# A change to a kernel

A Trainium2 kernel in raw Bass for eight cores. Each change is traced through the code before it is run; then its result is given, and at the end why.

## The inputs

From the reference program:

~~~python
D_MODEL = 1024
BATCH = 8
SEQ = 4096
DEPTH = 2
SSD_EXPAND = 2
SSD_D_INNER = SSD_EXPAND * D_MODEL
SSD_HEAD_DIM = 64
SSD_N_HEADS = SSD_D_INNER // SSD_HEAD_DIM
SSD_N_GROUPS = 8
SSD_HEADS_PER_GROUP = SSD_N_HEADS // SSD_N_GROUPS
SSD_D_STATE = 128
SSD_CONV_WIDTH = 4
SSD_CHUNK = 128
SSD_CONV_DIM = SSD_D_INNER + 2 * SSD_N_GROUPS * SSD_D_STATE
SSD_IN_DIM = SSD_D_INNER + SSD_CONV_DIM + SSD_N_HEADS
ATTN_HEAD_DIM = 64
ATTN_N_Q_HEADS = D_MODEL // ATTN_HEAD_DIM
ATTN_N_KV_HEADS = 4
ATTN_REP = ATTN_N_Q_HEADS // ATTN_N_KV_HEADS
ATTN_WINDOW = 128
ATTN_QKV_DIM = (ATTN_N_Q_HEADS + 2 * ATTN_N_KV_HEADS) * ATTN_HEAD_DIM
D_FF = 4 * D_MODEL
N_MIXERS = 2
N_SSD_LAYERS = (DEPTH + 1) // 2
N_ATTN_LAYERS = DEPTH // 2
NORM_EPS = 1e-6
def setup_inputs(seed: int = 0) -> dict:
    key = jax.random.key(seed)
    ks = jax.random.split(key, 24)
    f32 = jnp.float32
    def normal(k, shape, scale):
        return jax.random.normal(k, shape, f32) * scale
    def gain(k, shape):
        return 1.0 + 0.05 * jax.random.normal(k, shape, f32)
    x = jax.random.normal(ks[0], (BATCH, SEQ, D_MODEL), f32)
    ssd_w_in = normal(ks[1], (N_SSD_LAYERS, D_MODEL, SSD_IN_DIM), D_MODEL ** -0.5)
    ssd_conv_w = normal(ks[2], (N_SSD_LAYERS, SSD_CONV_WIDTH, SSD_CONV_DIM), SSD_CONV_WIDTH ** -0.5)
    ssd_conv_b = normal(ks[3], (N_SSD_LAYERS, SSD_CONV_DIM), 0.02)
    dt0 = jnp.exp(jax.random.uniform(ks[4], (N_SSD_LAYERS, SSD_N_HEADS), f32,
                                     math.log(1e-3), math.log(1e-1)))
    ssd_dt_bias = dt0 + jnp.log(-jnp.expm1(-dt0))
    ssd_a_log = jnp.log(jax.random.uniform(ks[5], (N_SSD_LAYERS, SSD_N_HEADS), f32, 1.0, 16.0))
    ssd_d = gain(ks[6], (N_SSD_LAYERS, SSD_N_HEADS))
    ssd_norm_w = gain(ks[7], (N_SSD_LAYERS, SSD_D_INNER))
    ssd_w_out = normal(ks[8], (N_SSD_LAYERS, SSD_D_INNER, D_MODEL), SSD_D_INNER ** -0.5)
    attn_w_qkv = normal(ks[9], (N_ATTN_LAYERS, D_MODEL, ATTN_QKV_DIM), D_MODEL ** -0.5)
    attn_b_qkv = normal(ks[10], (N_ATTN_LAYERS, ATTN_QKV_DIM), 0.02)
    attn_sinks = normal(ks[11], (N_ATTN_LAYERS, ATTN_N_Q_HEADS), 1.0)
    attn_w_o = normal(ks[12], (N_ATTN_LAYERS, ATTN_N_Q_HEADS * ATTN_HEAD_DIM, D_MODEL),
                      (ATTN_N_Q_HEADS * ATTN_HEAD_DIM) ** -0.5)
    attn_b_o = normal(ks[13], (N_ATTN_LAYERS, D_MODEL), 0.02)
    mlp_w_up = normal(ks[14], (DEPTH, D_MODEL, D_FF), D_MODEL ** -0.5)
    mlp_w_down = normal(ks[15], (DEPTH, D_FF, D_MODEL), D_FF ** -0.5)
    mix_pre_norm = gain(ks[16], (DEPTH, D_MODEL))
    mix_post_norm = gain(ks[17], (DEPTH, D_MODEL))
    ffn_pre_norm = gain(ks[18], (DEPTH, D_MODEL))
    ffn_post_norm = gain(ks[19], (DEPTH, D_MODEL))
    return {
        "x": x,
        "ssd_w_in": ssd_w_in, "ssd_conv_w": ssd_conv_w, "ssd_conv_b": ssd_conv_b,
        "ssd_dt_bias": ssd_dt_bias, "ssd_a_log": ssd_a_log, "ssd_d": ssd_d,
        "ssd_norm_w": ssd_norm_w, "ssd_w_out": ssd_w_out,
        "attn_w_qkv": attn_w_qkv, "attn_b_qkv": attn_b_qkv, "attn_sinks": attn_sinks,
        "attn_w_o": attn_w_o, "attn_b_o": attn_b_o,
        "mlp_w_up": mlp_w_up, "mlp_w_down": mlp_w_down,
        "mix_pre_norm": mix_pre_norm, "mix_post_norm": mix_post_norm,
        "ffn_pre_norm": ffn_pre_norm, "ffn_post_norm": ffn_post_norm,
    }
~~~

## The kernel

This version passes the check below. Parts that the changes do not touch are left out, as marked.

~~~python
import numpy as np
from contextlib import ExitStack
import concourse.bass as bass
import concourse.mybir as mybir
from concourse.bass_utils import run_bass_kernel_spmd
F32, BF16 = mybir.dt.float32, mybir.dt.bfloat16
AF = mybir.ActivationFunctionType
ALU = mybir.AluOpType
AX = mybir.AxisListType
T = 512
NCH = 4
L = 4096
NT = L // T
# ... lines 14 to 16 left out
NITEM = 2 * NT
# ... lines 18 to 44 left out
    def inc(self, ins, key, by=1):
        self.n += by
        self.at[key] = self.n
        ins.then_inc(self.sem, by)
# ... lines 49 to 51 left out
    def wait_ge(self, sem, value):
        pass
# ... lines 54 to 69 left out
    def wait_ge(self, count, key):
        value = 0 if isinstance(self.e, Dry) else count.at[key]
        if value > self.seen.get(count, 0):
            self.seen[count] = value
            self.e.wait_ge(count.sem, value)
# ... lines 75 to 93 left out
def turns(*gens):
    gens = list(gens)
    while gens:
        for g in list(gens):
            try:
                step = next(g)
# ... lines 100 to 103 left out
def build():
# ... lines 105 to 120 left out
    cl_d = nc.dram_tensor("cum_l", [2, 3, 4, 32, 128], BF16, kind="Internal").ap()
    cr_d = nc.dram_tensor("cum_r", [2, 3, 32, T], BF16, kind="Internal").ap()
    with ExitStack() as es:
# ... lines 124 to 173 left out
        ynT = carve([16, T], BF16)
        zs = carve([NCH, 256], BF16)
        xraw = carve([4, T + 8], BF16)
        xcB = carve([3, T], BF16)
        xcC = [carve([T], BF16) for _ in range(2)]
        xbt = carve([NCH, 384], BF16)
        xdt, xw = carve([NCH, 256], BF16), carve([NCH, 256], BF16)
        DI = carve([4, 128], BF16)
        Eb = [carve([T], F32) for _ in range(2)]
        Gm = carve([T], F32)
        MT = carve([4, T], BF16)
        yi = [carve([512], F32) for _ in range(2)]
        yg = carve([NCH, 256], BF16)
        rhsG, lhsG = carve([4 * T], BF16), carve([4 * 128], BF16)
        dc = carve([T], F32)
        csp = carve([3, T], BF16)
        dt_t, cum_t, ecum, dte, ecl, clS = [carve([NCH, 32], F32) for _ in range(6)]
        diagc = carve([NCH, 32], F32)
# ... lines 192 to 196 left out
        Vt = carve([NCH + 1, 256], BF16)
        P4 = [carve([4, 256], BF16) for _ in range(2)]
        PT4 = [carve([1024], BF16) for _ in range(2)]
        ao = [carve([1024], BF16) for _ in range(2)]
# ... lines 201 to 209 left out
        wdt_in, matt_in, ind_in, bo_in = count("wdt_in"), count("matt_in"), count("ind_in"), count("bo_in")
# ... lines 211 to 217 left out
        cs_out = count("cs_out")
        cs_in = [count("cs_in%d" % i) for i in range(2)]
# ... lines 220 to 224 left out
        u_set, ut_set = count("u_set"), count("ut_set")
# ... lines 226 to 229 left out
        xdt_set, xw_set = count("xdt_set"), count("xw_set")
# ... lines 231 to 233 left out
        dt_act, dt_dve, tk_act, tk_dve = count("dt_act"), count("dt_dve"), count("tk_act"), count("tk_dve")
# ... lines 235 to 242 left out
        def units(lane):
            for k in range(NITEM):
                if lane == "A" and k < NT:
                    yield from range(U_SSD, U_SSD + 32)
                    for _ in range(2):
                        yield from range(U_OUT, U_OUT + 8)
                elif lane == "A":
                    yield from range(U_Q, U_Q + 6)
                    for _ in range(2):
                        yield from range(U_O, U_O + 4)
                else:
                    yield from range(U_UP[k // NT], U_UP[k // NT] + 16)
                    for _ in range(2):
                        yield from range(U_DN[k // NT], U_DN[k // NT] + 16)
# ... lines 257 to 265 left out
        def tensor_lanes(e, E):
# ... lines 267 to 276 left out
            def pre_chunk(key, c):
                bk = ps.take(E, "A", ("ut", key, c), (ut_set, (key, c))).bitcast(BF16)
# ... lines 279 to 287 left out
                    yield 3000
            def gemm(lane, job, freed_by, uT, w3, j):
                bk = ps.take(E, lane, job, freed_by)
# ... lines 291 to 297 stand in the diff
                        w3 = weights(lane, 2)
                        for kk in range(2):
                            for c in (2 * pr, 2 * pr + 1):
                                for half in range(2):
                                    if i == 0 and kk == 0:
                                        bk[c, half] = ps.take(E, lane, ("o", lane, item, c, half),
                                                              (post_set, (lane, item, c, half)))
                                        if extra:
# ... lines 306 to 309 left out
                                    m = e.matmul(bk[c, half], src[:, f, c * 128:(c + 1) * 128],
                                                 w3[:, kk, half * 512:(half + 1) * 512],
                                                 start=(f == 0 and not extra), stop=(f == 2 * nu - 1))
                        if i == nu - 1:
# ... lines 314 to 318 left out
                def src_ready(lane, item, f):
                    if lane == "B":
                        E.wait_ge(a_set, (item, f))
                    elif item < NT:
                        E.wait_ge(yt_set, (item, f // 2, f % 2))
                    else:
                        E.wait_ge(at_set, (item, NCH - 1))
# ... lines 326 to 330 left out
                        yield 3000
                for pr in range(2):
                    if pr == 0:
# ... lines 334 to 339 stand in the diff
                yield from post_tail(1)
            def ssd_a(t, g):
                w3 = weights("A", 8)
# ... lines 343 to 387 left out
                for c in range(NCH):
# ... lines 389 to 392 left out
                E.wait_ge(cs_in[g % 2], (t, g))
# ... lines 394 to 400 left out
            def ssd_b(t, g):
# ... lines 402 to 409 left out
                def intra(p):
                    bk = ps.take(E, "A", ("ya", t, g, p), (yi_set, (t, g, p, "sum")))
                    E.wait_ge(xdt_set, (t, g, p))
# ... lines 413 to 442 left out
                for _ in range(3):
                    yield 300
                bk = ps.take(E, "A", ("yt", t, g), (yt_set, (t, g, 1))).bitcast(BF16)
                for jj in range(2):
                    for c in range(NCH):
                        E.wait_ge(yn_set, (t, g, c))
                        m = e.transpose(bk[:, jj * 512 + c * 128:jj * 512 + (c + 1) * 128],
# ... lines 450 to 456 stand in the diff
                for f in range(8):
# ... lines 458 to 466 stand in the diff
                             start=True, stop=True)
                pe.inc(m, ("cl", t))
                bk = ps.take(E, "A", ("tk", t), (tk_dve, (t, "cum")))
                for c in range(NCH):
# ... lines 471 to 481 stand in the diff
                bk = [ps.take(E, "A", ("s", k, gi, i), (p_set, (k, gi, 2 * i + 1))) for i in range(2)]
                E.wait_ge(q_set, (k, 7))
                E.wait_ge(k_set, (k, 1))
# ... lines 485 to 534 left out
            def attention(k):
                E.wait_ge(ut_set, (("a", k), 3))
# ... lines 537 to 563 left out
                yield from project("A", k, aoT, 4, True)
            def lane_a():
                slot_of["A"] = 0
                E.wait_ge(cst_in, 0)
# ... lines 568 to 573 stand in the diff
            def lane_b():
                for m in range(NITEM):
                    slot_of["B"] = m + 1
                    E.wait_ge(ut_set, (("b", m), 3))
# ... lines 578 to 584 left out
                    yield from project("B", m, aT, 16, False)
            return lane_a(), lane_b()
        def scalar_lanes(e, E):
            njunk = [0]
            def square_sum(src, n, scale, accum, key):
# ... lines 590 to 593 left out
                sq_sum.inc(e.activation(junk[i % 2][:, 0:n], src, AF.Square, scale=scale, accum_out=accum), key)
# ... lines 595 to 602 left out
            def pre(k):
                key = ("a", k)
                for s in range(7):
                    if 1 <= s < 5:
# ... lines 607 to 613 stand in the diff
                        yield
                def pair(pr):
                    for _ in range(nu):
                        yield
                def post(pr):
                    E.wait_ge(pe, ("o", lane, item, pr))
                    for cc in range(2):
                        for half in range(2):
                            square_sum(ps.ap(("o", lane, item, 2 * pr + cc, half)), 512, 1.0 / 32.0,
                                       ssp[ln][:, cc, half:half + 1], (lane, item, 2 * pr + cc, half))
                    yield
                    for c in (2 * pr, 2 * pr + 1):
                        if lane == "A":
                            pre_chunk(("b", item), c, hbuf[c % 2], (post_set, (lane, item, c, 1)))
                        yield
                for pr in range(2):
                    if pr == 0:
# ... lines 631 to 636 stand in the diff
            def ssd_a(t, g):
                for j in range(4):
                    if j % 2 == 0:
                        E.wait_ge(pe, ("x", t, g, j))
                        xr_act.inc(e.activation(xraw[:, j, 3:3 + T], ps.ap(("x", t, g, j)), AF.Copy), (t, g, j))
                    yield
                for j in range(4):
                    E.wait_ge(pe, ("cv", t, g, j))
                    col = PC_CONVB + 4 * g + j
                    dst = xcB[:, j, :] if j < 3 else xcC[g % 2]
                    xc_set.inc(e.activation(dst, ps.ap(("cv", t, g, j)), AF.Silu, bias=pcols[:, col:col + 1]), (t, g, j))
                    yield
                for p in range(2):
                    E.wait_ge(pe, ("z", t, g, p))
                    if g or t:
                        E.wait_ge(yg_set, (t, g - 1, p) if g else (t - 1, 7, p))
                    z_set.inc(e.activation(zs[:, 2 * p:2 * p + 2, :], ps.ap(("z", t, g, p)).rearrange("p (c f) -> p c f", c=2),
                                           AF.Silu), (t, g, p))
                    yield
                for p in range(2):
                    if p == 0:
                        E.wait_ge(pe, ("tr", t, g, p))
                        if g or t:
                            E.wait_ge(xdt_set, (t, g - 1, 1) if g else (t - 1, 7, 1))
                        tb = ps.ap(("tr", t, g, p)).bitcast(BF16)
                        xb_act.inc(e.activation(xbt[:, 0:2, :], tb[:, 0:768].rearrange("p (c f) -> p c f", c=2), AF.Copy),
                                   (t, g, p))
                    yield
                yield
                for j in range(4):
                    E.wait_ge(pe, ("R", t, g, j))
                    if j >= 2:
                        E.wait_ge(mt_set, (t, g, j - 2))
                    elif g or t:
                        E.wait_ge(mt_set, (t, g - 1, j + 2) if g else (t - 1, 7, j + 2))
                    e_set.inc(e.activation(Eb[j % 2], ps.ap(("R", t, g, j)), AF.Exp), (t, g, j))
                    yield
# ... lines 674 to 680 left out
            def ssd_b(t, g):
# ... lines 682 to 704 left out
                tb = ps.ap(("yt", t, g)).bitcast(BF16)
                for jj in range(2):
                    col = PC_SNW + 2 * g + jj
# ... lines 708 to 714 stand in the diff
                dt_act.inc(e.activation(dc[0:64, :], ps.ap(("dt", t))[0:64, :], AF.Exp, bias=pcols[0:64, PC_DTB:PC_DTB + 1]),
                           (t, "exp"))
# ... lines 717 to 735 stand in the diff
                if gi >= 2 or k > NT:
                    E.wait_ge(pe, ("pt", k, gi - 2) if gi >= 2 else ("pt", k - 1, gi + 14))
                    E.wait_ge(rden_set, (k, gi - 2, "sum") if gi >= 2 else (k - 1, gi + 14, "sum"))
                for i in range(4):
                    p_set.inc(e.activation(P4[par][:, i, :], ps.ap(("s", k, gi, i // 2))[:, (i % 2) * 256:(i % 2) * 256 + 256],
                                           AF.Exp, bias=negm[par][:, i:i + 1], scale=0.125, accum_out=rsum[par][:, i:i + 1]),
                              (k, gi, i))
                esk_act.inc(e.activation(esk[par], esk[par], AF.Exp), (k, gi))
# ... lines 744 to 762 left out
            def attention(k):
# ... lines 764 to 778 left out
                yield from turns(groups(k), pre(k + 1) if k + 1 < NITEM else iter(()))
                yield from project("A", k, 4)
            def lane_a():
# ... lines 782 to 787 stand in the diff
                for m in range(NITEM):
                    for fc in range(32):
                        E.wait_ge(pe, ("up", m, fc))
# ... lines 791 to 794 left out
                    yield from project("B", m, 16)
# ... lines 796 to 801 left out
        def vector_lanes(e, E):
# ... lines 803 to 805 left out
            def ut_chunk(key, c, uT, norm):
                E.wait_ge(pe, ("ut", key, c))
                w = pcols[:, PC_NW + 8 * norm:PC_NW + 8 * norm + 8].unsqueeze(2).broadcast_to([128, 8, 128])
                ut_set.inc(e.tensor_tensor(uT[:, :, c * 128:(c + 1) * 128],
                                           ps.ap(("ut", key, c)).bitcast(BF16).rearrange("p (f t) -> p f t", f=8), w, ALU.mult),
                           (key, c))
            def pre(k):
                for s in range(7):
                    if 1 <= s < 5:
                        c = s - 1
                        E.wait_ge(h_in[c % 2], ("pre", k, c))
                        u_chunk(("a", k), c, hbuf[c % 2])
# ... lines 818 to 824 stand in the diff
                        yield
                def post_tail(pr):
                    for c in (2 * pr, 2 * pr + 1):
                        if lane == "A":
                            ut_chunk(("b", item), c, uTB, 1 if item < NT else 3)
                        yield
                def residual(pr, cc):
                    c = 2 * pr + cc
                    E.wait_ge(rsp_set, (lane, item, pr))
                    E.wait_ge(wp_in[ln], item // NT)
                    hb = hbuf[2 * ln + cc]
                    for half in range(2):
                        bk = ps.ap(("o", lane, item, c, half))
                        pn_mul.inc(e.scalar_tensor_tensor(bk, bk, rsp[ln][:, cc:cc + 1], wpost[ln][:, half * 512:(half + 1) * 512],
                                                          ALU.mult, ALU.mult), (lane, item, c, half))
                    E.wait_ge(h_in[2 * ln + cc], ("post", lane, item, c))
                    for half in range(2):
                        bk = ps.ap(("o", lane, item, c, half))
                        hs = hb[:, half * 512:(half + 1) * 512]
                        E.wait_ge(pn_mul, (lane, item, c, half))
                        post_set.inc(e.tensor_tensor(hs, bk, hs, ALU.add), (lane, item, c, half))
                for pr in range(2):
                    if pr == 0:
# ... lines 848 to 853 stand in the diff
                    yield
                    residual(pr, 1)
                    if lane == "A":
                        for c in (2 * pr, 2 * pr + 1):
                            u_chunk(("b", item), c, hbuf[c % 2])
                    yield
                yield from post_tail(1)
            def ssd_a(t, g):
# ... lines 862 to 881 left out
                for p in range(2):
                    if p == 1:
                        E.wait_ge(pe, ("tr", t, g, p))
                        if g or t:
                            E.wait_ge(xdt_set, prev + (1,))
# ... lines 887 to 892 left out
                g_set.inc(e.tensor_tensor(Gm.rearrange("p (c t) -> p c t", c=NCH),
                                          ps.ap(("G", t, g)).rearrange("p (c t) -> p c t", c=NCH),
                                          cst[:, C_MASK:C_MASK + 128].unsqueeze(1).broadcast_to([128, NCH, 128]), ALU.mult), (t, g))
# ... lines 896 to 917 left out
            def ssd_b(t, g):
# ... lines 919 to 952 left out
                yield
                E.wait_ge(rsg_set, (t, g))
                for c in range(NCH):
# ... lines 956 to 962 stand in the diff
                    E.wait_ge(yg_set, (t - 1, 7, 0))
                dt_dve.inc(e.tensor_scalar(atmp[32:64, :], dc[32:64, :], nA[32:64, 0:1], None, ALU.mult), (t, "a"))
                E.wait_ge(dt_dve, (t, "a"))
                for c in range(NCH):
                    cs = slice(c * 128, (c + 1) * 128)
                    m = e.tensor_tensor_scan(dc[32:64, cs], ones_f[32:64, :], atmp[32:64, cs], 0.0, ALU.mult, ALU.add)
                dt_dve.inc(m, (t, "cum"))
                E.wait_ge(dt_dve, (t, "cum"))
                dt_dve.inc(e.tensor_copy(csp[32:64, 0, :], dc[32:64, :]), (t, "hi"))
                E.wait_ge(dt_dve, (t, "hi"))
                dt_dve.inc(e.tensor_tensor(atmp[32:64, :], dc[32:64, :], csp[32:64, 0, :], ALU.subtract), (t, "r1"))
                E.wait_ge(dt_dve, (t, "r1"))
                dt_dve.inc(e.tensor_copy(csp[32:64, 1, :], atmp[32:64, :]), (t, "mid"))
                E.wait_ge(dt_dve, (t, "mid"))
                dt_dve.inc(e.tensor_tensor(atmp[32:64, :], atmp[32:64, :], csp[32:64, 1, :], ALU.subtract), (t, "r2"))
                E.wait_ge(dt_dve, (t, "r2"))
                dt_dve.inc(e.tensor_copy(csp[32:64, 2, :], atmp[32:64, :]), (t, "lo"))
                for c in range(NCH):
                    last = c * 128 + 127
                    m = e.tensor_scalar(diagc[32:64, c, :], cst[32:64, C_ID + 32:C_ID + 64], dc[32:64, last:last + 1], None,
# ... lines 983 to 992 stand in the diff
                tk_dve.inc(e.tensor_copy(dt_t, tb[:, :, 0:32]), (t, "dt"))
                tk_dve.inc(e.tensor_copy(cum_t, tb[:, :, 32:64]), (t, "cum"))
                E.wait_ge(tk_dve, (t, "cum"))
                tk_dve.inc(e.tensor_tensor(dte, clS, cum_t, ALU.subtract), (t, "dte"))
# ... lines 997 to 1007 stand in the diff
                if gi >= 2 or k > NT:
                    E.wait_ge(p_set, (k, gi - 2, 3) if gi >= 2 else (k - 1, gi + 14, 3))
                for i in range(2):
                    E.wait_ge(pe, ("s", k, gi, i))
                    mr_set.inc(e.reduce_max(mr[par][:, 2 * i:2 * i + 2],
                                            ps.ap(("s", k, gi, i)).rearrange("p (a b) -> p a b", a=2), AX.X), (k, gi, i))
                E.wait_ge(mr_set, (k, gi, 1))
                nm_set.inc(e.scalar_tensor_tensor(negm[par], mr[par], -0.125, nsink[:, gs], ALU.mult, ALU.min), (k, gi, "m"))
                E.wait_ge(nm_set, (k, gi, "m"))
                nm_set.inc(e.tensor_tensor(esk[par], negm[par], nsink[:, gs], ALU.subtract), (k, gi))
            def groups(k):
                row_max(k, 0)
                yield
                for gi in range(16):
                    par = gi % 2
# ... lines 1023 to 1026 left out
                    pt_set.inc(e.tensor_copy(PT4[par], ps.ap(("pt", k, gi)).bitcast(BF16)), (k, gi))
                    E.wait_ge(esk_act, (k, gi))
                    rden_set.inc(e.tensor_tensor(rden[par], esk[par], rsum[par], ALU.add), (k, gi, "sum"))
                    E.wait_ge(rden_set, (k, gi, "sum"))
                    rden_set.inc(e.reciprocal(rden[par], rden[par]), (k, gi))
# ... lines 1032 to 1037 left out
                    ao_set.inc(e.tensor_tensor(o, ps.ap(("pv", k, gi))[:, 0:256].rearrange("p (h d) -> p h d", h=4),
                                               rden[par].unsqueeze(2).broadcast_to([128, 4, 64]), ALU.mult), (k, gi))
# ... lines 1040 to 1042 left out
            def attention(k):
                if k == NT:
# ... lines 1045 to 1060 left out
                else:
# ... lines 1062 to 1066 left out
                    kv_dve.inc(e.tensor_copy(Vt[:, 0, :], Vt[:, NCH, :]), (k, "V0"))
                for _ in range(10):
# ... lines 1069 to 1077 left out
                yield from project("A", k, 4)
            def lane_a():
# ... lines 1080 to 1084 left out
                E.wait_ge(prep_in, 0)
                E.wait_ge(init_a, "nA")
                init_v.inc(e.tensor_scalar(nsink, prep[:, PR_SINK:PR_SINK + 16], -1.0, None, ALU.mult), "nsink")
                init_v.inc(e.tensor_scalar(nA[0:64, :], nA[0:64, :], -1.0, None, ALU.mult), "nA")
# ... lines 1089 to 1094 stand in the diff
                for m in range(NITEM):
                    for fc in range(32):
                        E.wait_ge(relu_set, (m, fc))
                        a_set.inc(e.tensor_tensor(aT[:, fc, :], rl[fc % 2], ps.ap(("up", m, fc)), ALU.mult), (m, fc))
                        yield
                    yield from project("B", m, 16)
            return lane_a(), lane_b()
        def gpsimd_lanes(e, E):
# ... lines 1103 to 1105 left out
                E.wait_ge(rsa_set, (key, c, "eps"))
                rsa_set.inc(e.tensor_tensor(rsa[:, c:c + 1], ssa[:, c:c + 1], mhalf[:, 0:1], ALU.pow), (key, c))
            def pre(k):
                for s in range(7):
# ... lines 1110 to 1116 stand in the diff
                        yield
                def post_tail(pr):
                    for c in range(2):
                        yield
                for pr in range(2):
                    if pr == 0:
# ... lines 1123 to 1128 stand in the diff
                    rsp_set.inc(e.tensor_tensor(rsp[ln], ssp[ln][:, :, 0], ssp[ln][:, :, 1], ALU.add), key + ("sum",))
                    E.wait_ge(rsp_set, key + ("sum",))
                    rsp_set.inc(e.tensor_scalar(rsp[ln], rsp[ln], EPS, None, ALU.add), key + ("eps",))
                    E.wait_ge(rsp_set, key + ("eps",))
                    rsp_set.inc(e.tensor_tensor(rsp[ln], rsp[ln], mhalf[:, 0:2], ALU.pow), key)
                    yield
                    for c in (2 * pr, 2 * pr + 1):
                        if lane == "A":
                            pre_chunk(("b", item), c)
                        yield
                yield from post_tail(1)
            def ssd_a(t, g):
                for _ in range(10):
                    yield
                cs = slice(4 * g, 4 * g + 4)
                prev = (t, g - 1) if g else (t - 1, 7)
                for p in range(2):
                    E.wait_ge(xb_dve if p else xb_act, (t, g, p))
                    E.wait_ge(tk_dve, (t, "w"))
                    pc = slice(2 * p, 2 * p + 2)
                    src = xbt[:, pc, 0:256].rearrange("p c (h d) -> p c h d", h=4)
                    if g or t:
                        E.wait_ge(pe, ("sn",) + prev + (p,))
                    xw_set.inc(e.tensor_tensor(xw[:, pc, :].rearrange("p c (h d) -> p c h d", h=4), src,
                                               per_head(dte[:, pc, cs], 2), ALU.mult), (t, g, p))
                    if g or t:
                        E.wait_ge(pe, ("ya",) + prev + (p,))
                    xdt_set.inc(e.tensor_tensor(xdt[:, pc, :].rearrange("p c (h d) -> p c h d", h=4), src,
                                                per_head(dt_t[:, pc, cs], 2), ALU.mult), (t, g, p))
                    yield
                for _ in range(5):
                    yield
            def ssd_b(t, g):
                for _ in range(8):
# ... lines 1163 to 1165 left out
                E.wait_ge(rsg_set, (t, g, "eps"))
                if g or t:
                    E.wait_ge(yn_set, (t, g - 1, 3) if g else (t - 1, 7, 3))
# ... lines 1169 to 1185 stand in the diff
                    yield
                    yield
                    if gi % 4 == 1 and gi > 4:
# ... lines 1189 to 1192 left out
            def attention(k):
                for _ in range(12):
                    yield
                yield from turns(groups(k), pre(k + 1) if k + 1 < NITEM else iter(()))
                yield from project("A", k, 4)
            def lane_a():
                wdt_in.inc(e.dma_start(out=wdt.rearrange("p a b -> p (a b)"), in_=wdt_d[:, :]), 0, 16)
                ind_in.inc(e.dma_start(out=rhsG, in_=ind_d[:, 0:2048]), "rhs", 16)
                ind_in.inc(e.dma_start(out=lhsG, in_=ind_d[:, 2048:2560]), 0, 16)
                di_cast.inc(e.dma_start(out=db_d.rearrange("g p f -> (g p) f"), in_=di_d.rearrange("g p f -> (g p) f")), 0, 16)
                matt_in.inc(e.dma_start(out=matt_b, in_=msk_d[:, :]), 0, 16)
# ... lines 1204 to 1209 stand in the diff
                for m in range(NITEM):
                    for fc in range(32):
                        yield
                    yield from project("B", m, 16)
            return lane_a(), lane_b()
        def sync_lanes(e, E):
# ... lines 1216 to 1218 left out
            def stage_rows(lane, item):
                if lane == "A":
                    return (x_d, h_d[0]) if item < NT else (h_d[1], h_d[2])
                return (h_d[0], h_d[1]) if item < NT else (h_d[2], o_d)
            def written(lane, item, c):
                if lane == "A" and item >= NT:
                    E.wait_ge(h_out[2 + c % 2], ("B", item - NT, c))
                elif lane == "B":
                    E.wait_ge(h_out[c % 2], ("A", item, c))
            def pre(k):
                for s in range(7):
                    if s < 4:
# ... lines 1231 to 1235 left out
                        elif k == 1:
                            E.wait_ge(u_set, (("a", 0), s + 2))
                        written("A", k, s)
# ... lines 1239 to 1245 stand in the diff
                    if c >= 2:
                        E.wait_ge(h_out[b], (lane, item, c - 2))
                        if lane == "A":
                            E.wait_ge(u_set, (("b", item), c - 2))
                    elif lane == "A" and item + 1 < NITEM:
                        E.wait_ge(u_set, (("a", item + 1), c + 2))
                    elif item:
                        E.wait_ge(h_out[b], (lane, item - 1, c + 2))
                        if lane == "A":
                            E.wait_ge(u_set, (("b", item - 1), c + 2))
                    written(lane, item, c)
                    h_in[b].inc(e.dma_start(out=hbuf[b], in_=rows(stage_rows(lane, item)[0], item % NT, c)),
                                ("post", lane, item, c), 16)
                def pair(pr):
                    for i in range(nu):
                        if i == nu - 2:
                            fetch(2 * pr)
                            fetch(2 * pr + 1)
                        yield
                def post_tail(pr):
                    for c in range(2):
                        yield
                for pr in range(2):
                    if pr == 0:
# ... lines 1270 to 1275 stand in the diff
                    for c in (2 * pr, 2 * pr + 1):
                        b = 2 * ln + c % 2
                        E.wait_ge(post_set, (lane, item, c, 1))
                        h_out[b].inc(e.dma_start(out=rows(stage_rows(lane, item)[1], item % NT, c), in_=hbuf[b]),
                                     (lane, item, c), 16)
                    yield
                yield from post_tail(1)
# ... lines 1283 to 1289 stand in the diff
                    E.wait_ge(cs_out, t)
                if g >= 2 or t:
                    E.wait_ge(pe, ("R", t, g - 2, 3) if g >= 2 else ("R", t - 1, g + 6, 3))
                cs_in[g % 2].inc(e.dma_start(out=lhsG[p0:p0 + 12, :],
                                             in_=cl_d[par].rearrange("i c h s -> (i c) (h s)")[:, 512 * g:512 * g + 512]),
                                 (t, g, "l"), 16)
# ... lines 1296 to 1301 stand in the diff
                di_in.inc(e.dma_start(out=DI.rearrange("p j q -> p (j q)"), in_=db_d[g]), (t, g), 16)
                for _ in range(8):
                    yield
# ... lines 1305 to 1332 stand in the diff
                    yield
                    yield
                    if gi % 4 == 1 and gi > 4:
# ... lines 1336 to 1339 left out
            def new_post_weights(ln, item):
                if item == NT:
                    E.wait_ge(post_set, ("AB"[ln], NT - 1, 3, 1))
                    wp_in[ln].inc(e.dma_start(out=wpost[ln], in_=wp_d[2 + ln]), 1, 16)
            def attention(k):
                if k == NT:
                    new_post_weights(0, k)
                    E.wait_ge(pe, ("o", "A", NT - 1, 1))
                    E.wait_ge(yn_set, (NT - 1, 7, 3))
                    bo_in.inc(e.dma_start(out=bo_f, in_=bo_d[:, :]), 0, 16)
                for _ in range(12):
                    yield
                yield from turns(groups(k), pre(k + 1) if k + 1 < NITEM else iter(()))
                yield from project("A", k, 4)
            def lane_a():
                cst_in.inc(e.dma_start(out=cst, in_=cst_d[:, :]), 0, 16)
                pcols_in.inc(e.dma_start(out=pcols, in_=pc_d[:, :]), 0, 16)
                prep_in.inc(e.dma_start(out=prep, in_=pr_d[:, :]), 0, 16)
# ... lines 1358 to 1363 stand in the diff
                for m in range(NITEM):
                    for fc in range(32):
                        if fc == 0:
                            new_post_weights(1, m)
                        yield
                    yield from project("B", m, 16)
# ... lines 1370 to 1398 left out
        for lane, steps in zip("AB", tensor_lanes(dry, Engine(dry))):
# ... lines 1400 to 1405 left out
        for lane in "AB":
# ... lines 1407 to 1413 left out
        order = [lane for _, lane, _ in sorted(timed)]
        def run(lanes):
            a, b = lanes
            for i, lane in enumerate(order):
                now[0] = i
                next(a if lane == "A" else b)
                yield i
            for g in (a, b):
                for _ in g:
                    raise AssertionError("steps left over")
        def tensor_program(e):
# ... lines 1425 to 1427 left out
            for _ in run(tensor_lanes(e, E)):
                pass
        def scalar_program(e):
            for _ in run(scalar_lanes(e, Engine(e))):
                pass
        def vector_program(e):
            for _ in run(vector_lanes(e, Engine(e))):
# ... lines 1435 to 1458 left out
        counts = [c for c in (*back_out["A"], *back_out["B"], di_cast, cst_in, pcols_in, prep_in, wdt_in, matt_in, ind_in, bo_in, *wp_in, *wA_in, *wB_in, *cA_in, *cB_in,
                              *h_in, *h_out, cs_out, *cs_in, di_in, pe, init_v, init_a, init_p, ssa_set, sq_sum,
                              rsa_set, rsp_set, rsg_set, u_set, ut_set, pn_mul, post_set, relu_set, a_set, z_set, xr_act, xr_dve, xc_set,
                              xb_act, xb_dve, xdt_set, xw_set, g_set, e_set, mt_set, yi_set, s_dve, sb_set, yg_set, yn_set,
                              yt_set, dt_act, dt_dve, tk_act, tk_dve, q_set, k_set, kv_dve, mr_set, nm_set, p_set, pt_set,
# ... lines 1464 to 1584 left out
~~~

## The check

Each version is built for the chip and then run in the instruction-level simulator with its race detector on. The run must end, and the outputs must be finite and agree with the reference within bounds. A version can fail by a data race, a semaphore race, a deadlock, NaN or inf, wrong values, a read of memory that it has not written, or a refusal by the build. The simulator fills memory that was never written with NaN and refuses most reads of bytes that still belong to an earlier tile. The race detector takes semaphore waits and drains, with what follows from them, as order. Queue order serves between TensorE's matmuls and transposes, except in the row-tile case below; on another engine it does not order a compute instruction's write after an earlier compute instruction's read, whatever the distance. It also counts as data races, when nothing orders them, two engines on one PSUM bank and 32-partition quadrant, reads included; two matmuls from different row tiles of one tiling mode into one bank and quadrant; and two Pool instructions in which different Q7 cores both read or both write the same 16 partitions, the cores being counted from each operand's start partition. A wait on an engine's compute instruction covers its earlier compute instructions. Most reads of SBUF or PSUM bytes last written under another tensor's name are refused, padding included.

## Change 1, to the kernel above

~~~diff
--- before.py
+++ after.py
@@ -291,7 +291,7 @@
                 for f in range(8):
                     m = e.matmul(bk, w3[:, f, j * 128:(j + 1) * 128], uT[:, f, :], start=(f == 0), stop=(f == 7))
                 pe.inc(m, job)
-            def project(lane, item, src, nu, extra):
+            def project(lane, item, src, nu, extra, between=()):
                 def pair(pr):
                     bk = {}
                     for i in range(nu):
@@ -334,6 +334,7 @@
                         yield from pair(0)
                     else:
                         yield from post_tail(0)
+                        yield from between
                         yield from pair(1)
                     for _ in range(3):
                         yield 4500
@@ -450,7 +451,7 @@
                                         yg[:, c, jj * 128:(jj + 1) * 128], ident_b)
                 pe.inc(m, ("yt", t, g))
                 yield
-            def ssd(t):
+            def dt_product(t):
                 E.wait_ge(ut_set, (("a", t), 3))
                 E.wait_ge(wdt_in, 0)
                 bk = ps.take(E, "A", ("dt", t), (dt_act, (t, "exp")))
@@ -458,9 +459,7 @@
                     m = e.matmul(bk[0:64, :], wdt[:, f, :], uTA[:, f, :], start=(f == 0), stop=(f == 7))
                 pe.inc(m, ("dt", t))
                 yield
-                a0 = ssd_a(t, 0)
-                for _ in range(8):
-                    yield next(a0)
+            def dt_turned(t):
                 bk = ps.take(E, "A", ("cl", t), (tk_dve, (t, "clS")))
                 E.wait_ge(dt_dve, (t, "diag"))
                 m = e.matmul(bk[:, 0:128], ones_f[32:64, :], diagc[32:64, :, :].rearrange("p a b -> p (a b)"),
@@ -471,11 +470,20 @@
                     m = e.transpose(bk[:, c * 128:(c + 1) * 128], dc[:, c * 128:(c + 1) * 128], cst[:, C_ID:C_ID + 128])
                 pe.inc(m, ("tk", t))
                 yield
+            def ssd(t):
+                E.wait_ge(ut_set, (("a", t), 3))
+                a0 = ssd_a(t, 0)
+                if t == 0:
+                    for _ in range(8):
+                        yield next(a0)
+                    yield from dt_turned(0)
                 yield from a0
                 for g in range(7):
                     yield from turns(ssd_a(t, g + 1), ssd_b(t, g))
                 yield from turns(ssd_b(t, 7), pre(t + 1))
-                yield from project("A", t, ynT, 8, False)
+                if t + 1 < NT:
+                    yield from dt_product(t + 1)
+                yield from project("A", t, ynT, 8, False, dt_turned(t + 1) if t + 1 < NT else ())
             def scores(k, gi):
                 c, kc, jp = gi // 4, gi % 4 // 2, gi % 2
                 mo = 256 if k == NT and c == 0 else 0
@@ -568,6 +576,7 @@
                 E.wait_ge(init_v, "zeros")
                 E.wait_ge(ind_in, 0)
                 yield from pre(0)
+                yield from dt_product(0)
                 for k in range(NITEM):
                     slot_of["A"] = k
                     yield from (ssd(k) if k < NT else attention(k))
@@ -607,7 +616,7 @@
                         c = s - 1
                         pre_chunk(key, c, hbuf[c % 2], (h_in[c % 2], ("pre", k, c)))
                     yield
-            def project(lane, item, nu):
+            def project(lane, item, nu, between=()):
                 ln = "AB".index(lane)
                 def post_tail(pr):
                     for c in (2 * pr, 2 * pr + 1):
@@ -631,6 +640,7 @@
                         yield from pair(0)
                     else:
                         yield from post_tail(0)
+                        yield from between
                         yield from pair(1)
                     yield from post(pr)
                 yield from post_tail(1)
@@ -708,7 +718,7 @@
                     yt_set.inc(e.activation(ynT[:, 2 * g + jj, :], tb[:, jj * 512:(jj + 1) * 512], AF.Identity,
                                             scale=pcols[:, col:col + 1]), (t, g, jj))
                 yield
-            def ssd(t):
+            def dt_product(t):
                 E.wait_ge(pe, ("dt", t))
                 if t:
                     E.wait_ge(cs_out, t - 1)
@@ -717,19 +727,25 @@
                 E.wait_ge(dt_act, (t, "exp"))
                 dt_act.inc(e.activation(dc[0:64, :], dc[0:64, :], AF.Ln, bias=1.0), (t, "ln"))
                 yield
-                a0 = ssd_a(t, 0)
-                for _ in range(8):
-                    yield next(a0)
+            def dt_turned(t):
                 E.wait_ge(tk_dve, (t, "dte"))
                 tk_act.inc(e.activation(ecum, cum_t, AF.Exp), (t, "ecum"))
                 tk_act.inc(e.activation(ecl, clS, AF.Exp), (t, "ecl"))
                 tk_act.inc(e.activation(dte, dte, AF.Exp), (t, "dte"))
                 yield
+            def ssd(t):
+                a0 = ssd_a(t, 0)
+                if t == 0:
+                    for _ in range(8):
+                        yield next(a0)
+                    yield from dt_turned(0)
                 yield from a0
                 for g in range(7):
                     yield from turns(ssd_a(t, g + 1), ssd_b(t, g))
                 yield from turns(ssd_b(t, 7), pre(t + 1))
-                yield from project("A", t, 8)
+                if t + 1 < NT:
+                    yield from dt_product(t + 1)
+                yield from project("A", t, 8, dt_turned(t + 1) if t + 1 < NT else ())
             def softmax(k, gi):
                 par = gi % 2
                 E.wait_ge(nm_set, (k, gi))
@@ -782,6 +798,7 @@
                 E.wait_ge(pcols_in, 0)
                 init_a.inc(e.activation(nA[0:64, :], pcols[0:64, PC_ALOG:PC_ALOG + 1], AF.Exp), "nA")
                 yield from pre(0)
+                yield from dt_product(0)
                 for k in range(NITEM):
                     yield from (ssd(k) if k < NT else attention(k))
             def lane_b():
@@ -818,7 +835,7 @@
                     if s >= 3:
                         ut_chunk(("a", k), s - 3, uTA, 0 if k < NT else 2)
                     yield
-            def project(lane, item, nu):
+            def project(lane, item, nu, between=()):
                 ln = "AB".index(lane)
                 def pair(pr):
                     for _ in range(nu):
@@ -848,6 +865,7 @@
                         yield from pair(0)
                     else:
                         yield from post_tail(0)
+                        yield from between
                         yield from pair(1)
                     yield
                     residual(pr, 0)
@@ -956,7 +974,7 @@
                     yn_set.inc(e.tensor_scalar(yg[:, c, :], yg[:, c, :], rsg[:, c:c + 1], None, ALU.mult), (t, g, c))
                 yield
                 yield
-            def ssd(t):
+            def dt_product(t):
                 E.wait_ge(dt_act, (t, "ln"))
                 E.wait_ge(init_v, "nA")
                 if t:
@@ -983,10 +1001,10 @@
                                         ALU.mult)
                 dt_dve.inc(m, (t, "diag"))
                 yield
-                a0 = ssd_a(t, 0)
-                for _ in range(8):
-                    yield next(a0)
+            def dt_turned(t):
                 E.wait_ge(pe, ("cl", t))
+                if t:
+                    E.wait_ge(xdt_set, (t - 1, 7, 1))
                 tk_dve.inc(e.tensor_copy(clS.rearrange("p c h -> p (c h)"), ps.ap(("cl", t))[:, 0:128]), (t, "clS"))
                 E.wait_ge(pe, ("tk", t))
                 tb = ps.ap(("tk", t)).rearrange("p (c h) -> p c h", c=NCH)
@@ -997,11 +1015,19 @@
                 E.wait_ge(tk_act, (t, "dte"))
                 tk_dve.inc(e.tensor_tensor(dte, dte, dt_t, ALU.mult), (t, "w"))
                 yield
+            def ssd(t):
+                a0 = ssd_a(t, 0)
+                if t == 0:
+                    for _ in range(8):
+                        yield next(a0)
+                    yield from dt_turned(0)
                 yield from a0
                 for g in range(7):
                     yield from turns(ssd_a(t, g + 1), ssd_b(t, g))
                 yield from turns(ssd_b(t, 7), pre(t + 1))
-                yield from project("A", t, 8)
+                if t + 1 < NT:
+                    yield from dt_product(t + 1)
+                yield from project("A", t, 8, dt_turned(t + 1) if t + 1 < NT else ())
             def row_max(k, gi):
                 par = gi % 2
                 gs = slice(4 * gi % 16, 4 * gi % 16 + 4)
@@ -1089,6 +1115,7 @@
                 E.wait_ge(init_v, "nA")
                 E.wait_ge(pcols_in, 0)
                 yield from pre(0)
+                yield from dt_product(0)
                 for k in range(NITEM):
                     yield from (ssd(k) if k < NT else attention(k))
             def lane_b():
@@ -1110,7 +1137,7 @@
                     if 1 <= s < 5:
                         pre_chunk(("a", k), s - 1)
                     yield
-            def project(lane, item, nu):
+            def project(lane, item, nu, between=()):
                 ln = "AB".index(lane)
                 def pair(pr):
                     for _ in range(nu):
@@ -1123,6 +1150,7 @@
                         yield from pair(0)
                     else:
                         yield from post_tail(0)
+                        yield from between
                         yield from pair(1)
                     key = (lane, item, pr)
                     E.wait_ge(sq_sum, (lane, item, 2 * pr + 1, 1))
@@ -1169,17 +1197,23 @@
                 rsg_set.inc(e.tensor_tensor(rsg, ssg, mhalf, ALU.pow), (t, g))
                 for _ in range(3):
                     yield
+            def dt_product(t):
+                yield
+            def dt_turned(t):
+                yield
             def ssd(t):
-                yield
                 a0 = ssd_a(t, 0)
-                for _ in range(8):
-                    yield next(a0)
-                yield
+                if t == 0:
+                    for _ in range(8):
+                        yield next(a0)
+                    yield from dt_turned(0)
                 yield from a0
                 for g in range(7):
                     yield from turns(ssd_a(t, g + 1), ssd_b(t, g))
                 yield from turns(ssd_b(t, 7), pre(t + 1))
-                yield from project("A", t, 8)
+                if t + 1 < NT:
+                    yield from dt_product(t + 1)
+                yield from project("A", t, 8, dt_turned(t + 1) if t + 1 < NT else ())
             def groups(k):
                 yield
                 for gi in range(16):
@@ -1204,6 +1238,7 @@
                 init_p.inc(e.memset(mhalf, -0.5), 0)
                 E.wait_ge(init_p, 0)
                 yield from pre(0)
+                yield from dt_product(0)
                 for k in range(NITEM):
                     yield from (ssd(k) if k < NT else attention(k))
             def lane_b():
@@ -1239,7 +1274,7 @@
                         h_in[s % 2].inc(e.dma_start(out=hbuf[s % 2], in_=rows(stage_rows("A", k)[0], k % NT, s)),
                                         ("pre", k, s), 16)
                     yield
-            def project(lane, item, nu):
+            def project(lane, item, nu, between=()):
                 ln = "AB".index(lane)
                 def fetch(c):
                     b = 2 * ln + c % 2
@@ -1270,6 +1305,7 @@
                         yield from pair(0)
                     else:
                         yield from post_tail(0)
+                        yield from between
                         yield from pair(1)
                     yield
                     yield
@@ -1283,7 +1319,8 @@
             def ssd_a(t, g):
                 p0 = 64 * (g % 2)
                 par = t % 2
-                for _ in range(9):
+                late = 0 if g else 4
+                for _ in range(late):
                     yield
                 if g == 0:
                     E.wait_ge(ind_in, 0)
@@ -1296,6 +1333,8 @@
                 cs_in[g % 2].inc(e.dma_start(out=rhsG[p0 + 12:p0 + 15, :],
                                              in_=cr_d[par].rearrange("i h s -> i (h s)")[:, 4 * T * g:4 * T * g + 4 * T]),
                                  (t, g), 16)
+                for _ in range(9 - late):
+                    yield
                 if g or t:
                     E.wait_ge(pe, ("ya", t, g - 1, 1) if g else ("ya", t - 1, 7, 1))
                 E.wait_ge(di_cast, 0)
@@ -1305,28 +1344,31 @@
             def ssd_b(t, g):
                 for _ in range(11):
                     yield
+            def dt_product(t):
+                yield
+            def dt_turned(t):
+                par = t % 2
+                E.wait_ge(dt_dve, (t, "lo"))
+                if t >= 2:
+                    E.wait_ge(cs_in[1], (t - 2, 7))
+                for s in range(3):
+                    cs_out.inc(e.dma_start(out=cl_d[par, s].rearrange("c h s -> h c s"),
+                                           in_=csp[32:64, s, :].rearrange("p (c s) -> p c s", c=NCH)), (t, "l", s), 16)
+                cs_out.inc(e.dma_start(out=cr_d[par].rearrange("i h s -> h i s"), in_=csp[32:64, :, :]), t, 16)
+                yield
             def ssd(t):
-                par = t % 2
+                a0 = ssd_a(t, 0)
                 if t == 0:
-                    E.wait_ge(ind_in, 0)
-                yield
-                a0 = ssd_a(t, 0)
-                for i in range(8):
-                    if i == 3:
-                        E.wait_ge(dt_dve, (t, "lo"))
-                        if t >= 2:
-                            E.wait_ge(cs_in[1], (t - 2, 7))
-                        for s in range(3):
-                            cs_out.inc(e.dma_start(out=cl_d[par, s].rearrange("c h s -> h c s"),
-                                                   in_=csp[32:64, s, :].rearrange("p (c s) -> p c s", c=NCH)), (t, "l", s), 16)
-                        cs_out.inc(e.dma_start(out=cr_d[par].rearrange("i h s -> h i s"), in_=csp[32:64, :, :]), t, 16)
-                    yield next(a0)
-                yield
+                    for _ in range(8):
+                        yield next(a0)
+                    yield from dt_turned(0)
                 yield from a0
                 for g in range(7):
                     yield from turns(ssd_a(t, g + 1), ssd_b(t, g))
                 yield from turns(ssd_b(t, 7), pre(t + 1))
-                yield from project("A", t, 8)
+                if t + 1 < NT:
+                    yield from dt_product(t + 1)
+                yield from project("A", t, 8, dt_turned(t + 1) if t + 1 < NT else ())
             def groups(k):
                 yield
                 for gi in range(16):
@@ -1358,6 +1400,7 @@
                 for ln in range(2):
                     wp_in[ln].inc(e.dma_start(out=wpost[ln], in_=wp_d[ln]), 0, 16)
                 yield from pre(0)
+                yield from dt_product(0)
                 for k in range(NITEM):
                     yield from (ssd(k) if k < NT else attention(k))
             def lane_b():
~~~

### Trace

1. Hunks in diff order, without judgement.
 - Tensor: `project` gains `between=()`, run after `post_tail(0)` and before `pair(1)`. `ssd` is split into `dt_product` (writes the bank `("dt", t)`), `dt_turned` (banks `("cl", t)` and `("tk", t)`) and the rest. `lane_a` calls `dt_product(0)` after `pre(0)`.
 - Scalar: the same split. `dt_product` holds Exp and Ln into `dc`, and `dt_turned` holds `ecum`, `ecl`, `dte`.
 - Vector: the same split. `dt_product` makes `dc`, `csp`, `diagc`; `dt_turned` makes `clS`, `dt_t`, `cum_t`, `dte`, with a new wait on `xdt_set` for t > 0.
 - Pool: only yields move.
 - Sync: in `ssd_a` the yields before the cs_in loads go from 9 to `late` (4 for g = 0, otherwise 0), and `9 - late` yields follow the loads. The four `cs_out` stores move out of the 8-step loop into `dt_turned`.

2. Step counts per lane, since every engine advances by the one `order` list. `dt_product` has one yield on every engine, and so has `dt_turned`. Sync `ssd_a` for g = 0 yields 4 + 5 + 8 = 17, and for g ≥ 1 yields 0 + 9 + 8 = 17; before the change it was 9 + 8 = 17. The check `raise AssertionError("steps left over")` is therefore not provoked by these counts.

3. Tensor, t = 0. `pre(0)`, then `dt_product(0)` waits on `ut_set (("a", 0), 3)` and `wdt_in`, both issued without any dependence on the dt chain. Its eight matmuls increment `pe` under `("dt", 0)`. Scalar `dt_product(0)` waits on that key and does Exp, then Ln after `dt_act (t, "exp")`. Vector `dt_product(0)` waits on `dt_act (0, "ln")` and runs through `(0, "lo")` and `(0, "diag")`. None of these, on the printed lines, needs a step later on its own queue, so `csp` for t = 0 is produced.

4. Tensor `dt_turned(0)` waits on `dt_dve (0, "diag")` and comes after eight steps of `a0`, as before. Vector `dt_turned(0)` waits on `("cl", 0)` and `("tk", 0)`, then on `tk_act (0, "dte")`, which scalar gives after `tk_dve (0, "dte")`. Those orders match the earlier ones.

5. Sync, t = 0, where the order of stores and loads is reworked. The new code is
 `a0 = ssd_a(t, 0)`, `if t == 0: for _ in range(8): yield next(a0)`, `yield from dt_turned(0)`.
 The generator starts with `late = 0 if g else 4` and `for _ in range(late): yield`. By hand, for t = 0 and g = 0: calls 1 to 4 of `next(a0)` each stop at one of the four yields. Call 5 leaves that loop and enters `if g == 0:`, with `E.wait_ge(ind_in, 0)` and `E.wait_ge(cs_out, t)`.

6. Question: what raises `cs_out` to the value of key 0, and where is it issued? The increments are the three `cs_out.inc(... (t, "l", s), 16)` and the `cr_d` store with key `t`, so the wait needs 3 × 16 + 16 = 64. The only printed issuer is sync `dt_turned`. For t = 0 it is called after all eight `next(a0)` calls, three calls after call 5. Nothing at t = 0 calls it earlier: `lane_a` on sync runs `pre(0)` and `dt_product(0)`, and that `dt_product` is a bare `yield`.

7. Could the wait be skipped? `Engine.wait_ge` drops a wait only if `value > self.seen.get(count, 0)` is false. Sync has seen nothing of `cs_out` before, so seen is 0 and 64 > 0. A value of 0 is used only for `Dry`, which is not this engine. Could the table have no entry for the key yet? Tensor waits on `dt_dve` and vector on `pe` within the same design, so the counts must be known ahead of emission; the lines that do this are left out. The wait is emitted with 64.

8. Could the store pass the wait? Both sit in the instruction stream of the sync engine. The Trainium skill's DMA page says that DMA engines do not wait on semaphores and that any wait happens on the issuing sequencer before dispatch. The SP sequencer therefore stands at `cs_out >= 64` and never reaches the `dma_start` calls of `dt_turned(0)`. The semaphore stays at 0. Lane B is merged into the same stream, so its loads stop too.

9. The removed code for comparison. The old loop put the stores at `if i == 3`, before the fourth `next(a0)`, and the old generator had nine yields before its `cs_out` wait, so the wait came after the loop of eight. The change moved the wait earlier (call 5) and the stores later (after call 8). The removed wait on `ind_in` at the top of `ssd` is still covered by the one in `ssd_a`, and `cs_in[1], (t - 2, 7)` travels with the stores.

10. What follows on other engines at t = 0: tensor waits on `cs_in (0, 0)` for the R products, fed by the loads into `lhsG` and `rhsG` that stand behind the stuck wait. Scalar waits on `("R", 0, 0, j)`, and everything after it starves. No other queue can raise `cs_out`.

11. Remaining places, t ≥ 1. `dt_turned(t + 1)` on sync runs inside `project("A", t)`, and `a0` of the next item then meets its `cs_out` wait afterwards, so that order is sound. On vector the new wait `xdt_set (t - 1, 7, 1)` covers Pool's reads of `dt_t` for the old item, and since the `xw_set` instruction for the same p precedes it on Pool, a wait on it covers the `dte` reads as well. `ecum` and `ecl` are overwritten by scalar while their readers lie in lines left out; that cannot be settled here, and it lies after item 0's `cs_out` wait in any case.

12. Weighing: the ring in steps 5 to 8 is on one queue, holds on every schedule, and is met in the first item before any t ≥ 1 code. Any race in the rearranged later items would come after it. The forecast is that the run stops with SP waiting for its own later DMAs, whether the build or the simulator reports it.

Verdict before the run: it deadlocks (chance of passing: 3 in 100).

### Result

The version deadlocked.

~~~text
DeadlockException: Deadlock detected!
simulate(): machine quiescent with 5 timeline(s) still parked — deadlock:
  Core 0: SP waits for an instruction of its own.
  Core 0: SP is stuck at I-48799 (EventSemaphore, just before kernel.py:1330): cs_out (Sem148) is 0 and must be >= 64. SP I-48805 (DMACopy, kernel.py:1355) would add 16, but comes 6 instructions after this wait, on the same engine; 31 more instructions would add to it.
  Core 0: ACT is stuck at I-30299 (EventSemaphore, just before kernel.py:682): pe (Sem152) is 20 and must be >= 21. PE I-216 (Matmult, kernel.py:398) would add 1, but comes 2 instructions after I-214, where PE is stuck; 3523 more instructions would add to it.
  Core 0: PL is stuck at I-46750 (EventSemaphore, just before kernel.py:1427): back_outA3 (Sem103) is 0 and must be >= 16. SP I-48803 (DMACopy, kernel.py:1432) would add 16, but comes 4 instructions after I-48799, where SP is stuck; 9 more instructions would add to it.
  Core 0: PE is stuck at I-214 (EventSemaphore, just before kernel.py:398): cs_in0 (Sem149) is 0 and must be >= 32. SP I-48800 (DMACopy, kernel.py:1330) would add 16, but comes 1 instruction after I-48799, where SP is stuck; 63 more instructions would add to it.
  Core 0: DVE is stuck at I-37358 (EventSemaphore, just before kernel.py:920): e_set (Sem176) is 0 and must be >= 1. ACT I-30300 (Activation, kernel.py:682) would add 1, but comes 1 instruction after I-30299, where ACT is stuck; 255 more instructions would add to it.
~~~

## Trying a fix

Steps 5 to 8 found this ring. SP at I-48799 is the `E.wait_ge(cs_out, t)` that asks for 64, and I-48805 is a `cs_out` store of `dt_turned(0)`. Item 0 needs its old nine yields before that wait; later items already store first.

~~~diff
--- before.py
+++ after.py
@@ -1320,5 +1320,5 @@
                 p0 = 64 * (g % 2)
                 par = t % 2
-                late = 0 if g else 4
+                late = 0 if g else 4 if t else 9
                 for _ in range(late):
                     yield
~~~

For t = 0 and g = 0, eight `next(a0)` calls stop inside the nine yields, so `dt_turned(0)` issues its four stores before the wait for 64. The count stays 9 + 0 + 8 = 17. Later items keep their early loads. What remains is a hidden race or ring in items t >= 1: `atmp`, `ecum` and `ecl` are rewritten earlier, and some of their readers are left out. The printed waits there appear sound. Chance of passing: 84 in 100.

The patched version passed the check.

The run confirms the order: at t = 0 the four stores now precede the wait, which cures the ring; the patched version was not run on a chip. "Item 0 needs its old nine yields" is false: eight would hold all eight calls. Item 0 gives up its earlier `cs_in` loads, while later items and groups keep theirs. Storing in sync's `dt_product(0)` is another place, untested. The pass reports no fault over `atmp`, `ecum` and `ecl`.

## Why change 1 failed

The rule is that an engine cannot wait for an increment that only its own later instructions give; the trace and the message both show this. Before the change, the stores ran at `i == 3` and nine yields stood before the wait, so it came at the tenth call. A chip would hang too: the skill's DMA page puts semaphore waits on the issuing sequencer before dispatch (not run).

The trace in hindsight. The forecast before the run was right. Steps 5, 6 and 8 decided it and hold: the wait comes at call 5, the stores come after call 8, and SP holds everything behind the wait, which includes Pool's starvation through `back_outA3`. Step 10 foresaw PE's wait on `cs_in` and ACT's on the R products: the message names the stuck ACT's next instruction as one that adds to `e_set`. Step 7 rested on left-out lines for when the key table is filled; the result settles that the wait was emitted with 64. Step 11 left the overwriting of `ecum` and `ecl` open because their readers are not printed. The patched version keeps that code, and the check reported no fault there.

To carry over. When a producer is moved into a helper and its consumer's wait is moved ahead within a stepped generator on the same engine, count the generator calls in every kind of trip, the first included, so that the increments are issued before the wait that needs them.
